# Quartered load and split of the second input-projection unit, an earlier first projection on the tensor engine, and a reordered entry into the feed-forward loop

A Trainium2 kernel in raw Bass, reviewed for correctness before it was run.

## The reference

~~~python
import math
import jax, jax.numpy as jnp
from jax import lax
import numpy as np
D_MODEL = 1024
BATCH = 1
SEQ = 256
DEPTH = 1
ATTN_WIDTH = D_MODEL // 2
N_ATTN_HEADS = 8
HEAD_DIM = ATTN_WIDTH // N_ATTN_HEADS
LRU_WIDTH = D_MODEL - ATTN_WIDTH
N_LRU_BLOCKS = 8
LRU_BLOCK = LRU_WIDTH // N_LRU_BLOCKS
CONV_WIDTH = 4
LRU_C = 8.0
MOBA_BLOCK = 256
MOBA_TOPK = 3
Q_CHUNK = 16
D_FF = 4 * D_MODEL
IN_WIDTH = 3 * ATTN_WIDTH + 2 * LRU_WIDTH
LN_EPS = 1e-5
DEEPNORM_ALPHA = (2.0 * DEPTH) ** 0.25
DEEPNORM_BETA = (8.0 * DEPTH) ** -0.25
NEG_INF = -1e30
kernel_name = "hymba_moba_rglru_deepnorm_layer"
def layer_norm(x, g, b):
    xf = x.astype(jnp.float32)
    mu = jnp.mean(xf, axis=-1, keepdims=True)
    var = jnp.mean(jnp.square(xf - mu), axis=-1, keepdims=True)
    y = (xf - mu) * lax.rsqrt(var + LN_EPS) * g.astype(jnp.float32) + b.astype(jnp.float32)
    return y.astype(x.dtype)
def alibi_slopes(n_heads):
    h = jnp.arange(1, n_heads + 1, dtype=jnp.float32)
    return jnp.exp2(-8.0 * h / n_heads)
def moba_attention(q, k, v):
    B, S, H, Dh = q.shape
    nb = -(-S // MOBA_BLOCK)
    sp = nb * MOBA_BLOCK
    pad = sp - S
    def prep(t):
        t = jnp.pad(t, ((0, 0), (0, pad), (0, 0), (0, 0)))
        return t.transpose(0, 2, 1, 3)
    q, k, v = prep(q), prep(k), prep(v)
    kb = k.reshape(B, H, nb, MOBA_BLOCK, Dh)
    vb = v.reshape(B, H, nb, MOBA_BLOCK, Dh)
    n_chunks = sp // Q_CHUNK
    topk = min(MOBA_TOPK, nb - 1)
    q_blk = jnp.arange(sp) // MOBA_BLOCK
    if topk > 0:
        k_mean = jnp.mean(kb.astype(jnp.float32), axis=3)
        gate = jnp.einsum('bhtd,bhnd->bhtn', q.astype(jnp.float32), k_mean)
        fully_past = jnp.arange(nb)[None, :] < q_blk[:, None]
        gate = jnp.where(fully_past, gate, NEG_INF)
        _, sel = lax.top_k(gate, topk)
        sel = sel.astype(jnp.int32)
    else:
        sel = jnp.zeros((B, H, sp, 0), jnp.int32)
    sel_c = sel.reshape(B, H, n_chunks, Q_CHUNK, topk).transpose(2, 0, 1, 3, 4)
    q_c = q.reshape(B, H, n_chunks, Q_CHUNK, Dh).transpose(2, 0, 1, 3, 4)
    slopes = alibi_slopes(H)[None, :, None, None]
    bi = jnp.arange(B)[:, None, None, None]
    hi = jnp.arange(H)[None, :, None, None]
    key_off = jnp.arange(MOBA_BLOCK)
    scale = Dh ** -0.5
    def chunk_fn(args):
        c, qc, selc = args
        t = c * Q_CHUNK + jnp.arange(Q_CHUNK)
        own = (c * Q_CHUNK) // MOBA_BLOCK
        k_own = lax.dynamic_index_in_dim(kb, own, axis=2, keepdims=False)
        v_own = lax.dynamic_index_in_dim(vb, own, axis=2, keepdims=False)
        s_own = own * MOBA_BLOCK + key_off
        lo = jnp.einsum('bhqd,bhcd->bhqc', qc, k_own).astype(jnp.float32) * scale
        lo = lo - slopes * (t[:, None] - s_own[None, :])
        lo = jnp.where(s_own[None, :] <= t[:, None], lo, NEG_INF)
        kg = kb[bi, hi, selc]
        vg = vb[bi, hi, selc]
        s_past = selc[..., None] * MOBA_BLOCK + key_off
        lp = jnp.einsum('bhqd,bhqkcd->bhqkc', qc, kg).astype(jnp.float32) * scale
        lp = lp - slopes[..., None] * (t[:, None, None] - s_past)
        lp = jnp.where((selc < own)[..., None], lp, NEG_INF)
        n_past = topk * MOBA_BLOCK
        lp = lp.reshape(B, H, Q_CHUNK, n_past)
        p = jax.nn.softmax(jnp.concatenate([lp, lo], axis=-1), axis=-1).astype(v.dtype)
        out = jnp.einsum('bhqn,bhqnd->bhqd', p[..., :n_past],
                         vg.reshape(B, H, Q_CHUNK, n_past, Dh))
        out = out + jnp.einsum('bhqc,bhcd->bhqd', p[..., n_past:], v_own)
        return out
    out = lax.map(chunk_fn, (jnp.arange(n_chunks, dtype=jnp.int32), q_c, sel_c))
    out = out.transpose(1, 0, 3, 2, 4).reshape(B, sp, H * Dh)
    return out[:, :S]
def causal_depthwise_conv(x, w, b):
    S = x.shape[1]
    xp = jnp.pad(x, ((0, 0), (CONV_WIDTH - 1, 0), (0, 0)))
    y = b
    for kk in range(CONV_WIDTH):
        y = y + xp[:, kk:kk + S] * w[kk]
    return y
def block_diag_linear(x, w, b):
    xb = x.reshape(x.shape[0], x.shape[1], N_LRU_BLOCKS, LRU_BLOCK)
    y = jnp.einsum('bsnd,nde->bsne', xb, w).reshape(x.shape)
    return y + b
def rg_lru(x, w_rg, b_rg, w_ig, b_ig, lam):
    xf = x.astype(jnp.float32)
    r = jax.nn.sigmoid(block_diag_linear(x, w_rg, b_rg).astype(jnp.float32))
    i = jax.nn.sigmoid(block_diag_linear(x, w_ig, b_ig).astype(jnp.float32))
    log_a = -LRU_C * r * jax.nn.softplus(-lam.astype(jnp.float32))
    a = jnp.exp(log_a)
    u = jnp.sqrt(-jnp.expm1(2.0 * log_a)) * (i * xf)
    def combine(left, right):
        a1, b1 = left
        a2, b2 = right
        return a1 * a2, a2 * b1 + b2
    _, h = lax.associative_scan(combine, (a, u), axis=1)
    return h.astype(x.dtype)
def setup_inputs(seed: int = 0) -> dict:
    key = jax.random.key(seed)
    ks = jax.random.split(key, 20)
    f32 = jnp.float32
    L = DEPTH
    w_in = jax.random.normal(ks[1], (L, D_MODEL, IN_WIDTH), f32) * D_MODEL ** -0.5
    w_in = w_in.at[:, :, 2 * ATTN_WIDTH:3 * ATTN_WIDTH].multiply(DEEPNORM_BETA)
    conv_w = jax.random.normal(ks[2], (L, CONV_WIDTH, LRU_WIDTH), f32) * CONV_WIDTH ** -0.5
    conv_b = 0.02 * jax.random.normal(ks[3], (L, LRU_WIDTH), f32)
    w_rg = jax.random.normal(ks[4], (L, N_LRU_BLOCKS, LRU_BLOCK, LRU_BLOCK), f32) * LRU_BLOCK ** -0.5
    b_rg = 0.02 * jax.random.normal(ks[5], (L, LRU_WIDTH), f32)
    w_ig = jax.random.normal(ks[6], (L, N_LRU_BLOCKS, LRU_BLOCK, LRU_BLOCK), f32) * LRU_BLOCK ** -0.5
    b_ig = 0.02 * jax.random.normal(ks[7], (L, LRU_WIDTH), f32)
    a_c = jax.random.uniform(ks[8], (L, LRU_WIDTH), f32, 0.9, 0.999)
    a0 = a_c ** (1.0 / LRU_C)
    lru_lambda = jnp.log(a0) - jnp.log1p(-a0)
    w_out = jax.random.normal(ks[9], (L, D_MODEL, D_MODEL), f32) * D_MODEL ** -0.5 * DEEPNORM_BETA
    ln1_g = 1.0 + 0.02 * jax.random.normal(ks[10], (L, D_MODEL), f32)
    ln1_b = 0.02 * jax.random.normal(ks[11], (L, D_MODEL), f32)
    w_up = jax.random.normal(ks[12], (L, D_MODEL, D_FF), f32) * D_MODEL ** -0.5 * DEEPNORM_BETA
    b_up = 0.02 * jax.random.normal(ks[13], (L, D_FF), f32)
    w_down = jax.random.normal(ks[14], (L, D_FF, D_MODEL), f32) * D_FF ** -0.5 * DEEPNORM_BETA
    b_down = 0.02 * jax.random.normal(ks[15], (L, D_MODEL), f32)
    ln2_g = 1.0 + 0.02 * jax.random.normal(ks[16], (L, D_MODEL), f32)
    ln2_b = 0.02 * jax.random.normal(ks[17], (L, D_MODEL), f32)
    x = jax.random.normal(ks[0], (BATCH, SEQ, D_MODEL), f32)
    return {"x": x, "w_in": w_in, "conv_w": conv_w, "conv_b": conv_b,
            "w_rg": w_rg, "b_rg": b_rg, "w_ig": w_ig, "b_ig": b_ig,
            "lru_lambda": lru_lambda, "w_out": w_out, "ln1_g": ln1_g, "ln1_b": ln1_b,
            "w_up": w_up, "b_up": b_up, "w_down": w_down, "b_down": b_down,
            "ln2_g": ln2_g, "ln2_b": ln2_b}
def reference(x, w_in, conv_w, conv_b, w_rg, b_rg, w_ig, b_ig, lru_lambda, w_out,
              ln1_g, ln1_b, w_up, b_up, w_down, b_down, ln2_g, ln2_b):
    B, S, _ = x.shape
    for l in range(DEPTH):
        proj = jnp.einsum('bsd,de->bse', x, w_in[l])
        q, k, v, xr, gr = jnp.split(
            proj, [ATTN_WIDTH, 2 * ATTN_WIDTH, 3 * ATTN_WIDTH, 3 * ATTN_WIDTH + LRU_WIDTH], axis=-1)
        hs = (B, S, N_ATTN_HEADS, HEAD_DIM)
        attn = moba_attention(q.reshape(hs), k.reshape(hs), v.reshape(hs))
        xr = causal_depthwise_conv(xr, conv_w[l], conv_b[l])
        lru = rg_lru(xr, w_rg[l], b_rg[l], w_ig[l], b_ig[l], lru_lambda[l]) * jax.nn.gelu(gr)
        mix = jnp.einsum('bse,ed->bsd', jnp.concatenate([attn, lru], axis=-1), w_out[l])
        x = layer_norm(DEEPNORM_ALPHA * x + mix, ln1_g[l], ln1_b[l])
        h = jnp.square(jax.nn.relu(jnp.einsum('bsd,df->bsf', x, w_up[l]) + b_up[l]))
        h = jnp.einsum('bsf,fd->bsd', h, w_down[l]) + b_down[l]
        x = layer_norm(DEEPNORM_ALPHA * x + h, ln2_g[l], ln2_b[l])
    return x
_drawn_inputs = setup_inputs
def setup_inputs(seed=0):
    import zlib
    import numpy as np
    out = dict(_drawn_inputs(seed))
    spreads = {}
    factors = {'conv_b': 3.399,
     'b_rg': 64.0,
     'b_ig': 49.807,
     'ln1_g': 8.094,
     'ln1_b': 7.996,
     'b_up': 7.023,
     'b_down': 55.553,
     'ln2_g': 23.304,
     'ln2_b': 23.485}
    for name, (base, spread) in spreads.items():
        noise = np.random.default_rng([zlib.crc32(name.encode()), seed]).standard_normal(out[name].shape)
        drawn = base * np.exp(spread * noise) if base else spread * noise
        out[name] = __import__('jax').numpy.asarray(drawn.astype(out[name].dtype))
    for name, factor in factors.items():
        out[name] = (out[name] * factor).astype(out[name].dtype)
    return out
~~~

## The kernel before

This version passed the check below.

Parts that the change does not touch are left out, as marked.

~~~python
from contextlib import ExitStack
import concourse.bass as bass
from concourse import mybir
F32 = mybir.dt.float32
F32R = mybir.dt.float32r
ACT = mybir.ActivationFunctionType
ALU = mybir.AluOpType
AX = mybir.AxisListType
P = 128
BANK = 512
RING = 4
UNIT = 2048
NEG = -1e30
WARM = 14
LN_EPS = 1e-5
def hybrid_layer(nc, x, w_in, conv_w, conv_b, w_rg, b_rg, w_ig, b_ig, lru_lambda, w_out,
                 ln1_g, ln1_b, w_up, b_up, w_down, b_down, ln2_g, ln2_b, out):
    _, SEQ, D = x.shape
    DEPTH = w_in.shape[0]
    ST = SEQ // P
    KT = D // P
    LRU_W = conv_w.shape[2]
    JT = LRU_W // P
    TAPS = conv_w.shape[1]
    ATT_W = D - LRU_W
    BLK = w_rg.shape[2]
    HEADS = 8
    DH = ATT_W // HEADS
    FF = w_up.shape[2]
    GROUPS = FF // 512
    FG = 4
    HALF = 512
    ALPHA = (2.0 * DEPTH) ** 0.25
    SCALE = DH ** -0.5
    SLOPES = [2.0 ** (-8.0 * (h + 1) / HEADS) for h in range(HEADS)]
    assert DEPTH == 1 and ST == 2 and KT == 8 and JT == 4 and ATT_W == 512 and GROUPS == 8 and TAPS == 4
    K0, V0, XR0, GR0 = ATT_W, 2 * ATT_W, 3 * ATT_W, 3 * ATT_W + LRU_W
    UNIT_COLS = [XR0, XR0 + 256, GR0, GR0 + 256, V0, V0 + 256, K0, 0, K0 + 256, 256]
    TILES = ([("xr", j) for j in range(4)] + [("gr", j) for j in range(4)]
             + [("v", j) for j in range(4)] + [("k", 0), ("k", 1), ("q", 0), ("q", 1)]
             + [("k", 2), ("k", 3), ("q", 2), ("q", 3)])
    N_IN = len(UNIT_COLS)
    N_OUT0 = N_IN
    N_UP0 = N_OUT0 + 4
    OUT_ROWS = [ATT_W, ATT_W + 256, 0, 256]
    def unit_u(g):
        return 4 * g + 12
    def unit_d(g):
        return 4 * g + 18
    LAST_D = 4 * (GROUPS - 1) + 16
    C_CW, C_CB, C_BR, C_BI, C_LAM, C_BUP = 0, 16, 20, 24, 28, 32
    N_PAR = C_BUP + FF // P
    with ExitStack() as ctx:
        def sb(name, shape, dt=F32):
            return ctx.enter_context(nc.sbuf_tensor(name, shape, dt))
        def sem(name):
            return ctx.enter_context(nc.semaphore(name))
# ... lines 58 to 70 left out
        XRP = SEQ + TAPS - 1
# ... lines 72 to 85 left out
        NB = 3 * P
# ... lines 87 to 90 left out
        gate_w = att[:, :, :].rearrange("p a b -> p (a b)")[:, 0:2 * JT * P].rearrange(
            "p (g j c) -> p g j c", g=2, j=JT)
        o_nat = sb("o_nat", [P, ST, 256])
        alibi = sb("alibi", [P, NB])
        ident = sb("ident", [P, P])
        rows = sb("rows", [N_PAR, P])
        par = sb("par", [P, N_PAR])
        sp = sb("sp", [P, 10, 4])
        maxes = sb("maxes", [P, 2 * HEADS])
        sums = sb("sums", [P, 2, ST, 4])
        rsums = sb("rsums", [P, 2, ST, 4])
        stats = sb("stats", [P, ST, 2, 6])
        mv = sb("mv", [P, ST, 4])
        eps = sb("eps", [P, 1])
        bank = [ctx.enter_context(nc.psum_tensor(f"bank{n}", [P, BANK], F32)) for n in range(8)]
        x_in = [sem(f"x_in{n}") for n in range(2)]
        first_in = [sem(f"first_in{q}") for q in range(4)]
        first_hi, first_lo = sem("first_hi"), sem("first_lo")
        raw_in = [sem(f"raw_in{n}") for n in range(RING)]
        par_in, ln1_in, ln2_in, gw_in = sem("par_in"), sem("ln1_in"), sem("ln2_in"), sem("gw_in")
        out_done = sem("out_done")
        const_ok = sem("const_ok")
        pool_step = sem("pool_step")
        hi_ok, lo_ok = sem("hi_ok"), sem("lo_ok")
        par_t, par_ok, sp_z, sp_step, sp_ok = (sem("par_t"), sem("par_ok"), sem("sp_z"), sem("sp_step"),
                                               sem("sp_ok"))
        xt_t, xt_hi_ok, xt_lo_ok = sem("xt_t"), sem("xt_hi_ok"), sem("xt_lo_ok")
        proj_ok, proj_out = sem("proj_ok"), sem("proj_out")
        conv_step, conv_ok = sem("conv_step"), sem("conv_ok")
        gates_ok, gates_out = sem("gates_ok"), sem("gates_out")
        tanh_ok, decay_ok, decay2_ok = sem("tanh_ok"), sem("decay_ok"), sem("decay2_ok")
        root2_ok, root_ok, ix_ok, u_ok = sem("root2_ok"), sem("root_ok"), sem("ix_ok"), sem("u_ok")
        scan_ok, lru_ok, lru_hi, lru_lo = sem("scan_ok"), sem("lru_ok"), sem("lru_hi"), sem("lru_lo")
        score_ok, logit_ok, max_ok, prob_ok = sem("score_ok"), sem("logit_ok"), sem("max_ok"), sem("prob_ok")
        max_half = sem("max_half")
        pt_ok, pt_out, pv_ok = sem("pt_ok"), sem("pt_out"), sem("pv_ok")
        rsum_ok, norm_ok, ot_ok, ot_hi, ot_lo = (sem("rsum_ok"), sem("norm_ok"), sem("ot_ok"), sem("ot_hi"),
                                                 sem("ot_lo"))
        mix_ok, mix_part, res_ok, ln_step = sem("mix_ok"), sem("mix_part"), sem("res_ok"), sem("ln_step")
        mv_ok, dev_ok, rdev_ok, x1_ok = sem("mv_ok"), sem("dev_ok"), sem("rdev_ok"), sem("x1_ok")
        up_ok, relu_ok, sq_ok, hhi_ok, hlo_ok = (sem("up_ok"), sem("relu_ok"), sem("sq_ok"), sem("hhi_ok"),
                                                 sem("hlo_ok"))
        rows_ok, rows_out, turned = sem("rows_ok"), sem("rows_out"), sem("turned")
        down_ok, res2_ok, y_ok, out_ok = sem("down_ok"), sem("res2_ok"), sem("y_ok"), sem("out_ok")
        w_in_k = w_in[0].rearrange("(k p) c -> p k c", p=P)
        w_up_k = w_up[0].rearrange("(k p) c -> p k c", p=P)
        w_out_k = w_out[0].rearrange("(k p) c -> p k c", p=P)
        w_dn_k = w_down[0].rearrange("(k p) c -> p k c", p=P)
        def cols8(ring, slot):
            return ring[:, slot, :].rearrange("p (k c) -> p k c", k=8)
        def rows2(ring, slot):
            return ring[:, slot, :].rearrange("p (k c) -> p k c", k=2)
        block = ctx.enter_context(nc.Block())
        @block.sync
        def _(sp_e):
            def load_params():
                for c, v in ((C_CW, conv_w), (C_CB, conv_b), (C_BR, b_rg), (C_BI, b_ig), (C_LAM, lru_lambda),
                             (C_BUP, b_up)):
                    src = (v.rearrange("l t (j p) -> (l t j) p", p=P) if len(v.shape) == 3
                           else v.rearrange("l (j p) -> (l j) p", p=P))
                    sp_e.dma_start(rows[c:c + src.shape[0], :], src).then_inc(par_in, 16)
            for half in range(2):
                c = slice(half * HALF, (half + 1) * HALF)
                sp_e.dma_start(xs[:, :, c], x[0].rearrange("(s p) d -> p s d", p=P)[:, :, c]).then_inc(x_in[half], 16)
                for q in range(2 * half, 2 * half + 2):
                    k = slice(2 * q, 2 * q + 2)
                    sp_e.dma_start(cols8(w_raw, 0)[:, k, :],
                                   w_in_k[:, k, UNIT_COLS[0]:UNIT_COLS[0] + 256]).then_inc(first_in[q], 16)
            for n, c in enumerate(UNIT_COLS):
                if n == 0:
                    continue
                if n == 2:
                    load_params()
                if n >= RING:
                    sp_e.wait_ge(lo_ok, n - RING + 1)
                sp_e.dma_start(cols8(w_raw, n % RING), w_in_k[:, :, c:c + 256]).then_inc(raw_in[n % RING], 16)
            for m, r in enumerate(OUT_ROWS):
                n = N_OUT0 + m
                sp_e.wait_ge(lo_ok, n - RING + 1)
                sp_e.dma_start(rows2(w_raw, n % RING),
                               w_out_k[:, r // P:r // P + 2, :]).then_inc(raw_in[n % RING], 16)
            def load_up(g, n):
                for m in range(2):
                    slot = (2 if isinstance(g, int) and g == 0 else 0) + m
                    sp_e.wait_ge(lo_ok, n + m - RING + 1)
                    sp_e.dma_start(cols8(w_raw, slot),
                                   w_up_k[:, :, bass.ds(g * 512 + m * 256, 256)]).then_inc(raw_in[slot], 16)
            def load_down(g, n, slot=2):
                for m in range(2):
                    sp_e.wait_ge(lo_ok, n + m - RING + 1)
                    sp_e.dma_start(rows2(w_raw, slot + m),
                                   w_dn_k[:, bass.ds(g * 4 + 2 * m, 2), :]).then_inc(raw_in[slot + m], 16)
            load_up(0, N_UP0)
            load_up(1, N_UP0 + 2)
# ... lines 185 to 189 left out
            for s in range(ST):
                for n in range(2):
                    sp_e.wait_ge(out_ok, 2 * s + n + 1)
                    sp_e.dma_start(out[0, s * P:(s + 1) * P, n * HALF:(n + 1) * HALF],
                                   xs[:, s, n * HALF:(n + 1) * HALF]).then_inc(out_done, 16)
            sp_e.wait_ge(out_done, 16 * 2 * ST)
        @block.gpsimd
        def _(pool):
            nc.gpsimd.memset(ident[:], 0.0).then_inc(pool_step, 1)
            pool.wait_ge(pool_step, 1)
            nc.gpsimd.affine_select(out=ident[:], in_=ident[:], compare_op=ALU.not_equal, fill=1.0, base=0,
# ... lines 201 to 204 left out
            pool.wait_ge(pool_step, 2)
            pool.wait_ge(lo_ok, 1)
            for n, w in enumerate((w_rg, w_ig)):
                blocks = w[0].rearrange("(j h) e f -> h e j f", h=2)
# ... lines 209 to 218 left out
            nc.gpsimd.affine_select(out=alibi[:, P:NB], in_=alibi[:, P:NB], compare_op=ALU.is_ge, fill=NEG,
                                    base=P, pattern=[[-1, 2 * P]], channel_multiplier=1).then_inc(const_ok, 1)
            pool.wait_ge(lo_ok, 5)
            for n, v in enumerate((ln1_g, ln1_b)):
                pool.dma_start(ln1[:, n, :], v[0:1, :].to_broadcast([P, D])).then_inc(ln1_in, 16)
# ... lines 224 to 227 left out
        def _(pe):
            def mm3(dst, a_hi, a_lo, b_hi, b_lo, start, stop):
                pe.matmul(dst, a_hi, b_hi, start=start, stop=False)
                pe.matmul(dst, a_hi, b_lo, start=False, stop=False)
                return pe.matmul(dst, a_lo, b_hi, start=False, stop=stop)
            def transpose_x(s, half, to):
                for q in range(4):
                    c = (4 * half + q) * P
                    t = pe.transpose(to[:, q * P:(q + 1) * P], xs[:, s, c:c + P], ident[:])
                t.then_inc(xt_t, 1)
            pe.wait_ge(const_ok, 1)
            for n in range(WARM):
                pe.transpose(bank[0][:, 0:P], ident[:], ident[:])
            for half in range(2):
                pe.wait_ge(x_in[half], 16)
                for s in range(ST):
                    transpose_x(s, half, bank[4 + 2 * half + s])
            def first_unit():
                hi, lo = cols8(w_hi, 0), cols8(w_lo, 0)
                for q in range(4):
                    pe.wait_ge(xt_lo_ok, 2 + 2 * (q // 2))
                    if q < 3:
                        pe.wait_ge(first_lo, q + 1)
                    else:
                        pe.wait_ge(lo_ok, 1)
                    for n in range(2):
                        c = slice(n * P, (n + 1) * P)
                        for k in range(2 * q, 2 * q + 2):
                            i = mm3(bank[n][:, 0:256], hi[:, k, c], lo[:, k, c], xt_hi[:, k, :], xt_lo[:, k, :],
                                    k == 0, k == KT - 1)
                        if q == 3:
                            i.then_inc(proj_ok, 1)
            def proj(n):
                kind, j = TILES[n]
                u = n // 2
                slot = u % RING
                hi, lo = cols8(w_hi, slot), cols8(w_lo, slot)
                dst = bank[n % 3][:, 0:256]
                pe.wait_ge(lo_ok, u + 1)
                if n >= 3:
                    pe.wait_ge(proj_out, n - 2)
                for k in range(KT):
                    first, last = k == 0, k == KT - 1
                    if kind == "v":
                        s = slice((n % 2) * P, (n % 2 + 1) * P)
                        i = mm3(dst, xt_hi[:, k, s], xt_lo[:, k, s], hi[:, k, :], lo[:, k, :], first, last)
                    else:
                        c = slice((n % 2) * P, (n % 2 + 1) * P)
                        i = mm3(dst, hi[:, k, c], lo[:, k, c], xt_hi[:, k, :], xt_lo[:, k, :], first, last)
                i.then_inc(proj_ok, 1)
            def gates():
                pe.wait_ge(gw_in, 4 * 16)
# ... lines 280 to 285 left out
            def scores(h):
                b, j, r = bank[4 + h % 2], h // 2, slice(DH * (h % 2), DH * (h % 2) + DH)
                if h == 0:
                    pe.wait_ge(gates_out, 2 * JT)
                pe.wait_ge(proj_out, (15, 16, 19, 20)[j])
                if h >= 2:
                    pe.wait_ge(logit_ok, h - 1)
# ... lines 293 to 322 left out
            def mix(s, n, part):
                units = {0: (10, 11), 1: (12,), 2: (13,)}[part]
                rows_at = {0: 4, 1: 0, 2: 2}[part]
                if part == 0:
                    pe.wait_ge(lru_lo, 1)
                    pe.wait_ge(proj_out, 20)
                    if s == 1 and n == 1:
                        pe.wait_ge(ot_lo, 1)
                else:
                    pe.wait_ge(ot_lo, part)
                for a, u in enumerate(units):
                    pe.wait_ge(lo_ok, u + 1)
                    for b in range(2):
                        k = rows_at + 2 * a + b
                        c = slice(n * HALF, (n + 1) * HALF)
                        i = mm3(bank[2 * s + n][:, :], cat_hi[:, k, s * P:(s + 1) * P],
                                cat_lo[:, k, s * P:(s + 1) * P], rows2(w_hi, u % RING)[:, b, c],
                                rows2(w_lo, u % RING)[:, b, c], k == 4, k == 3)
                if part == 2:
                    i.then_inc(mix_ok, 1)
                elif s == 1 and n == 1:
                    i.then_inc(mix_part, 1)
            first_unit()
            proj(2)
            pe.wait_ge(par_in, 6 * 16)
            pe.transpose(bank[3][:, 0:N_PAR], rows[:, :], ident[0:N_PAR, 0:N_PAR]).then_inc(par_t, 1)
            for n in range(3, 7):
                proj(n)
            gates()
            for n in range(7, 16):
                proj(n)
            pe.wait_ge(const_ok, 5)
            scores(0)
            scores(1)
            proj(16)
            turn_prob(0)
            scores(2)
            proj(17)
            values(0)
            turn_prob(1)
            scores(3)
            proj(18)
            values(1)
            turn_prob(2)
            proj(19)
            values(2)
            turn_prob(3)
# ... lines 370 to 395 left out
            for half in range(2):
                pe.wait_ge(x1_ok, half + 1)
                transpose_x(0, half, bank[6 + half])
            mix(1, 1, 2)
            def up(g, n, par2):
                for m in range(2):
                    hi, lo = cols8(w_hi, m), cols8(w_lo, m)
                    pe.wait_ge(lo_ok, n + m + 1)
                    pe.wait_ge(relu_ok, 4 * g - 6 + 2 * m)
                    for f in range(2):
# ... lines 406 to 410 left out
            def up_rows(g, s):
                base, n0 = (2, N_UP0) if g == 0 else (0, N_UP0 + 2)
                for m in range(2):
                    hi, lo = (u14_hi, u14_lo) if n0 + m == N_UP0 else (cols8(w_hi, base + m), cols8(w_lo, base + m))
                    pe.wait_ge(lo_ok, n0 + m + 1)
                    for k in range(KT):
                        i = mm3(bank[2 * s + g][:, m * 256:(m + 1) * 256], xt_hi[:, k, s * P:(s + 1) * P],
                                xt_lo[:, k, s * P:(s + 1) * P], hi[:, k, :], lo[:, k, :], k == 0, k == KT - 1)
                    i.then_inc(rows_ok, 1)
            def turn_rows(nth, g, s):
                pe.wait_ge(rows_out, nth + 1)
                for f in range(FG):
                    b = bank[4 + 2 * g + f // 2]
                    a = (f % 2) * SEQ + s * P
                    i = pe.transpose(b[:, a:a + P], h_rows[:, nth % 2, f * P:(f + 1) * P], ident[:])
                    if s == 1 and f % 2 == 1:
                        i.then_inc(up_ok, 1)
                    elif f == FG - 1:
                        i.then_inc(turned, 1)
            def down(g, par2, first=False, last=False):
                slot = 0 if last else 2
                pe.wait_ge(hlo_ok, 2 * g + 2)
                for s in range(ST):
                    if first and s == 1:
                        turn_rows(3, 1, 1)
                    for n in range(2):
                        c = slice(n * HALF, (n + 1) * HALF)
                        for f in range(FG):
                            if s == 0 and n == 0 and f % 2 == 0:
                                pe.wait_ge(lo_ok, (LAST_D if last else unit_d(g)) + f // 2 + 1)
                            i = mm3(bank[2 * s + n][:, :], ht_hi[:, par2, f, s * P:(s + 1) * P],
                                    ht_lo[:, par2, f, s * P:(s + 1) * P], rows2(w_hi, slot + f // 2)[:, f % 2, c],
                                    rows2(w_lo, slot + f // 2)[:, f % 2, c], first and f == 0, last and f == FG - 1)
                        if last:
                            i.then_inc(y_ok, 1)
                if not last:
# ... lines 447 to 449 left out
            up_rows(1, 0)
            for half in range(2):
                pe.wait_ge(x1_ok, 2 + half + 1)
                transpose_x(1, half, bank[4 + half])
            pe.wait_ge(xt_lo_ok, 8)
            turn_rows(0, 0, 0)
            up_rows(0, 1)
            turn_rows(1, 1, 0)
            turn_rows(2, 0, 1)
            up_rows(1, 1)
            pe.wait_ge(rows_out, 3)
            down(0, 0, first=True)
            with pe.Fori(1, GROUPS - 1, 2) as g:
                for q in range(2):
                    up(g + q + 1, unit_u(g + q + 1), q)
                    down(g + q, 1 - q)
            down(GROUPS - 1, 1, last=True)
        @block.scalar
        def _(act):
            A = nc.scalar.activation
            def x_hi(n, s, half, src):
                act.wait_ge(xt_t, n + 1)
                nc.scalar.copy(xt_hi[:, 4 * half:4 * half + 4, s * P:(s + 1) * P],
                               src[:, :].rearrange("p (k c) -> p k c", k=4)).then_inc(xt_hi_ok, 1)
            def unit_hi(slot, nth, user, uses):
                if isinstance(slot, int) and slot == 0:
                    nth = nth - 1
                act.wait_ge(raw_in[slot], 16 * nth)
                if user is not None:
                    act.wait_ge(user, uses)
                nc.scalar.copy(w_hi[:, slot, :], w_raw[:, slot, :]).then_inc(hi_ok, 1)
            def first_hi_part(q):
                k = slice(2 * q, 2 * q + 2)
                act.wait_ge(first_in[q], 16)
                nc.scalar.copy(cols8(w_hi, 0)[:, k, :], cols8(w_raw, 0)[:, k, :]).then_inc(
                    first_hi if q < 3 else hi_ok, 1)
            def u_hi(n):
                if n < RING:
                    user, uses = None, 0
                elif n < RING + N_IN:
                    user, uses = proj_ok, 2 * (n - RING + 1)
                else:
                    user, uses = ((mix_part, 1), (mix_part, 2), (mix_ok, 4))[n - N_UP0 - 1]
                unit_hi(n % RING, n // RING + 1, user, uses)
            def proj_evict(n):
                kind, j = TILES[n]
                src = bank[n % 3][:, 0:256]
                act.wait_ge(proj_ok, n + 1)
                if kind == "xr":
                    i = nc.scalar.copy(xrp[:, j, TAPS - 1:], src)
                elif kind == "gr":
                    i = A(gelu[:, j * SEQ:(j + 1) * SEQ], src, ACT.Gelu_apprx_tanh)
                elif kind == "v":
                    i = nc.scalar.copy(vs[:, j % 2, (j // 2) * 256:(j // 2 + 1) * 256], src)
                elif kind == "k":
                    i = nc.scalar.copy(kt[:, j, :], src)
                else:
                    i = nc.scalar.mul(qt[:, j, :], src, SCALE)
                i.then_inc(proj_out, 1)
            def exps(h):
                act.wait_ge(max_ok, h + 1)
                for s, c in ((0, slice(0, P)), (1, slice(P, NB))):
                    A(prob[:, h % 2, c], prob[:, h % 2, c], ACT.Exp, bias=maxes[:, 2 * h + s:2 * h + s + 1],
                      accum_out=sums[:, h // 4, s, h % 4:h % 4 + 1]).then_inc(prob_ok, 1)
            def out_hi(part):
                b = bank[3] if part == 0 else bank[7]
                act.wait_ge(ot_ok, part + 1)
                nc.scalar.copy(cat_hi[:, 2 * part:2 * part + 2, :],
                               b[:, :].rearrange("p (k c) -> p k c", k=2)).then_inc(ot_hi, 1)
            for half in range(2):
                for s in range(ST):
                    x_hi(2 * half + s, s, half, bank[4 + 2 * half + s])
                first_hi_part(2 * half)
                first_hi_part(2 * half + 1)
            u_hi(1)
            u_hi(2)
            act.wait_ge(const_ok, 2)
            proj_evict(0)
            u_hi(3)
            proj_evict(1)
            u_hi(4)
            act.wait_ge(sp_step, 2)
            A(sp[:, 1, :], sp[:, 0, :], ACT.Exp, scale=-1.0).then_inc(sp_z, 1)
            for n in range(2, 8):
                proj_evict(n)
                if n % 2:
                    u_hi(n // 2 + 4)
            for j in range(JT):
                act.wait_ge(gates_ok, j + 1)
                for n, (dst, c) in enumerate(((gate_r, C_BR), (gate_i, C_BI))):
                    A(dst[:, j * SEQ:(j + 1) * SEQ], bank[3 + j][:, n * SEQ:(n + 1) * SEQ], ACT.Sigmoid,
# ... lines 541 to 543 left out
            u_hi(8)
            act.wait_ge(sp_ok, 2)
            act.wait_ge(gates_out, 2 * JT)
            act.wait_ge(conv_ok, JT)
            for j in range(JT):
                c = slice(j * SEQ, (j + 1) * SEQ)
# ... lines 550 to 553 left out
            proj_evict(10)
            act.wait_ge(decay_ok, JT)
            act.wait_ge(tanh_ok, JT)
            A(gate_r, decay, ACT.Square).then_inc(decay2_ok, 1)
            proj_evict(11)
            u_hi(9)
            act.wait_ge(root2_ok, 1)
            A(root, root, ACT.Sqrt).then_inc(root_ok, 1)
            proj_evict(12)
# ... lines 563 to 566 left out
            exps(1)
            act.wait_ge(lru_ok, 1)
            nc.scalar.copy(cat_hi[:, 4:8, :], gelu.rearrange("p (k c) -> p k c", k=4)).then_inc(lru_hi, 1)
            proj_evict(16)
            u_hi(10)
# ... lines 572 to 583 left out
            out_hi(0)
            act.wait_ge(raw_in[2], 16 * 4)
            nc.scalar.copy(u14_hi, cols8(w_raw, 2)).then_inc(hi_ok, 1)
            out_hi(1)
            def deviation(i, s):
                act.wait_ge(mv_ok, i + 1)
                A(mv[:, s, 2:3], mv[:, s, 1:2], ACT.Sqrt, bias=eps[:]).then_inc(dev_ok, 1)
            deviation(0, 0)
            u_hi(15)
            x_hi(4, 0, 0, bank[6])
            x_hi(5, 0, 1, bank[7])
            u_hi(16)
            u_hi(17)
            act.wait_ge(ln2_in, 3 * 16)
            def rows_evict(nth, g, s):
                act.wait_ge(rows_ok, 2 * nth + 2)
                if nth == 2:
                    act.wait_ge(turned, 1)
                elif nth == 3:
                    act.wait_ge(turned, 2)
                nc.scalar.copy(h_rows[:, nth % 2, :], bank[2 * s + g][:, :]).then_inc(rows_out, 1)
            rows_evict(0, 0, 0)
            deviation(1, 1)
            rows_evict(1, 1, 0)
            x_hi(6, 1, 0, bank[4])
            x_hi(7, 1, 1, bank[5])
            unit_hi(2, 5, mix_part, 1)
            rows_evict(2, 0, 1)
            unit_hi(3, 5, rows_ok, 6)
            def hidden(g, par2, m):
                pe_pair = 2 * g + m
                act.wait_ge(up_ok, pe_pair + 1)
                if not (isinstance(g, int) and g == 0):
                    act.wait_ge(hlo_ok, pe_pair - 1)
                for f in range(2):
                    A(relu_h[:, m, f * SEQ:(f + 1) * SEQ], bank[4 + 2 * par2 + m][:, f * SEQ:(f + 1) * SEQ],
                      ACT.Relu, bias=par[:, bass.ds(C_BUP + 4 * g + 2 * m + f, 1)]).then_inc(relu_ok, 1)
                act.wait_ge(relu_ok, 2 * pe_pair + 2)
                A(ht_hi[:, par2, 2 * m:2 * m + 2, :], relu_h[:, m, :].rearrange("p (k c) -> p k c", k=2),
                  ACT.Square).then_inc(hhi_ok, 1)
            def down_hi(g):
                for m in range(2):
                    unit_hi(2 + m, g + 5, down_ok, g)
            hidden(0, 0, 0)
            hidden(0, 0, 1)
            rows_evict(3, 1, 1)
            with act.Fori(1, GROUPS - 1, 2) as g:
                for q in range(2):
                    for m in range(2):
                        hidden(g + q, 1 - q, m)
                        unit_hi(m, g + q + 5, up_ok, 2 * (g + q) + m + 1)
                    down_hi(g + q)
            hidden(GROUPS - 1, 1, 0)
            hidden(GROUPS - 1, 1, 1)
            for m in range(2):
                unit_hi(m, GROUPS + 4, up_ok, 2 * (GROUPS - 1) + m + 1)
            deviation(2, 0)
            deviation(3, 1)
        @block.vector
        def _(dve):
            V = nc.vector
            def x_lo(n, s, half, src):
                dst = (slice(None), slice(4 * half, 4 * half + 4), slice(s * P, (s + 1) * P))
                dve.wait_ge(xt_hi_ok, n + 1)
                V.tensor_tensor(xt_lo[dst], src[:, :].rearrange("p (k c) -> p k c", k=4),
                                xt_hi[dst].bitcast(F32), ALU.subtract).then_inc(xt_lo_ok, 1)
            def unit_lo(n, slot):
                dve.wait_ge(hi_ok, n + 1)
                V.tensor_tensor(w_lo[:, slot, :], w_raw[:, slot, :], w_hi[:, slot, :].bitcast(F32),
                                ALU.subtract).then_inc(lo_ok, 1)
            def u_lo(n):
                unit_lo(n, n % RING)
            steps = [0]
            def step(i):
                steps[0] += 1
                i.then_inc(sp_step, 1)
                dve.wait_ge(sp_step, steps[0])
            def first_lo_part(q):
                k = slice(2 * q, 2 * q + 2)
                if q < 3:
                    dve.wait_ge(first_hi, q + 1)
                else:
                    dve.wait_ge(hi_ok, 1)
                V.tensor_tensor(cols8(w_lo, 0)[:, k, :], cols8(w_raw, 0)[:, k, :],
                                cols8(w_hi, 0)[:, k, :].bitcast(F32), ALU.subtract).then_inc(
                    first_lo if q < 3 else lo_ok, 1)
            for half in range(2):
                for s in range(ST):
                    x_lo(2 * half + s, s, half, bank[4 + 2 * half + s])
                first_lo_part(2 * half)
                first_lo_part(2 * half + 1)
            u_lo(1)
            u_lo(2)
            dve.wait_ge(par_t, 1)
            V.tensor_copy(par[:], bank[3][:, 0:N_PAR]).then_inc(par_ok, 1)
            dve.wait_ge(par_ok, 1)
            lam = par[:, C_LAM:C_LAM + 4]
            step(V.tensor_scalar(sp[:, 2, :], lam, -1.0, None, ALU.mult))
            step(V.tensor_tensor(sp[:, 0, :], lam, sp[:, 2, :], ALU.max))
            def conv(j):
                dst = xc[:, j * SEQ:(j + 1) * SEQ]
                dve.wait_ge(proj_out, j + 1)
                V.tensor_scalar(dst, xrp[:, j, 0:SEQ], par[:, C_CW + j:C_CW + j + 1],
                                par[:, C_CB + j:C_CB + j + 1], ALU.mult, ALU.add).then_inc(conv_step, 1)
                for t in range(1, TAPS):
                    dve.wait_ge(conv_step, 3 * j + t)
                    c = C_CW + JT * t + j
                    V.scalar_tensor_tensor(dst, xrp[:, j, t:t + SEQ], par[:, c:c + 1], dst, ALU.mult,
                                           ALU.add).then_inc(conv_ok if t == TAPS - 1 else conv_step, 1)
            dve.wait_ge(const_ok, 2)
            conv(0)
# ... lines 695 to 732 left out
            def lru_split():
                dve.wait_ge(lru_hi, 1)
                V.tensor_tensor(cat_lo[:, 4:8, :], gelu.rearrange("p (k c) -> p k c", k=4),
                                cat_hi[:, 4:8, :].bitcast(F32), ALU.subtract).then_inc(lru_lo, 1)
            def logits(h):
                dve.wait_ge(score_ok, h + 1)
# ... lines 739 to 762 left out
            def out_lo(part):
                b = bank[3] if part == 0 else bank[7]
                dve.wait_ge(ot_hi, part + 1)
                V.tensor_tensor(cat_lo[:, 2 * part:2 * part + 2, :], b[:, :].rearrange("p (k c) -> p k c", k=2),
                                cat_hi[:, 2 * part:2 * part + 2, :].bitcast(F32), ALU.subtract).then_inc(ot_lo, 1)
            dve.wait_ge(const_ok, 5)
            logits(0)
# ... lines 770 to 791 left out
            normalise(1)
            dve.wait_ge(hi_ok, N_UP0 + 1)
            V.tensor_tensor(u14_lo, cols8(w_raw, 2), u14_hi.bitcast(F32), ALU.subtract).then_inc(lo_ok, 1)
            out_lo(1)
            def layer_norm(i, s, gain, shift, residual, done):
# ... lines 797 to 802 left out
                for n in range(2):
                    c = slice(n * HALF, (n + 1) * HALF)
                    if n == 0:
                        dve.wait_ge(mv_ok, i + 1)
                    V.scalar_tensor_tensor(xs[:, s, c], xs[:, s, c], mv[:, s, 0:1], gain[:, c], ALU.subtract,
                                           ALU.mult).then_inc(ln_step, 1)
                    if n == 0:
# ... lines 810 to 815 left out
            def ln1_of(s):
                def residual(n):
                    c = slice(n * HALF, (n + 1) * HALF)
                    dve.wait_ge(mix_ok, 2 * s + n + 1)
                    V.scalar_tensor_tensor(xs[:, s, c], xs[:, s, c], ALPHA, bank[2 * s + n][:, :], ALU.mult,
                                           ALU.add).then_inc(res_ok, 1)
                layer_norm(s, s, ln1[:, 0, :], ln1[:, 1, :], residual, x1_ok)
            dve.wait_ge(ln1_in, 2 * 16)
            ln1_of(0)
            x_lo(4, 0, 0, bank[6])
            x_lo(5, 0, 1, bank[7])
            u_lo(15)
            u_lo(16)
            u_lo(17)
            ln1_of(1)
            x_lo(6, 1, 0, bank[4])
            x_lo(7, 1, 1, bank[5])
            unit_lo(unit_d(0), 2)
            dve.wait_ge(ln2_in, 3 * 16)
            for s in range(ST):
                V.scalar_tensor_tensor(xs[:, s, :], xs[:, s, :], ALPHA, b_dn, ALU.mult, ALU.add).then_inc(res2_ok, 1)
            def hidden(g, par2, m):
                pair = 2 * g + m
                dve.wait_ge(relu_ok, 2 * pair + 2)
                V.tensor_tensor(sq_h[:, m, :], relu_h[:, m, :], relu_h[:, m, :], ALU.mult).then_inc(sq_ok, 1)
                dve.wait_ge(sq_ok, pair + 1)
                dve.wait_ge(hhi_ok, pair + 1)
                V.tensor_tensor(ht_lo[:, par2, 2 * m:2 * m + 2, :], sq_h[:, m, :].rearrange("p (k c) -> p k c", k=2),
                                ht_hi[:, par2, 2 * m:2 * m + 2, :].bitcast(F32), ALU.subtract).then_inc(hlo_ok, 1)
            def down_lo(g):
                for m in range(2):
                    unit_lo(unit_d(g) + m, 2 + m)
            unit_lo(unit_d(0) + 1, 3)
            hidden(0, 0, 0)
            hidden(0, 0, 1)
            with dve.Fori(1, GROUPS - 1, 2) as g:
                for q in range(2):
                    for m in range(2):
                        hidden(g + q, 1 - q, m)
                        unit_lo(unit_u(g + q + 1) + m, m)
                    down_lo(g + q)
            hidden(GROUPS - 1, 1, 0)
            hidden(GROUPS - 1, 1, 1)
            for m in range(2):
                unit_lo(LAST_D + m, m)
            dve.wait_ge(res2_ok, ST)
            for s in range(ST):
                def residual(n, s=s):
                    c = slice(n * HALF, (n + 1) * HALF)
                    dve.wait_ge(y_ok, 2 * s + n + 1)
                    V.tensor_tensor(xs[:, s, c], xs[:, s, c], bank[2 * s + n][:, :], ALU.add).then_inc(res_ok, 1)
                layer_norm(2 + s, s, ln2[:, 0, :], ln2[:, 1, :], residual, out_ok)
_INS = ["x", "w_in", "conv_w", "conv_b", "w_rg", "b_rg", "w_ig", "b_ig", "lru_lambda", "w_out",
        "ln1_g", "ln1_b", "w_up", "b_up", "w_down", "b_down", "ln2_g", "ln2_b"]
def kernel(**inputs):
# ... lines 871 to 876 left out
    for name in _INS:
        a = _np.ascontiguousarray(inputs[name])
        arrays[f"in_{name}_dram"] = a
        args.append(nc.dram_tensor(f"in_{name}_dram", a.shape, _mybir.dt.from_np(a.dtype), kind="ExternalInput").ap())
    out = nc.dram_tensor("out_dram", inputs["x"].shape, _mybir.dt.float32, kind="ExternalOutput").ap()
# ... lines 882 to 885 left out
~~~

## The change

The change shortens the start of the kernel by streaming weight unit 1 in quarters, as unit 0 already was. The tensor engine begins the first projection quarter as soon as the first half of x is transposed, and a few extra warm-up transposes bridge the wait. At the feed-forward entry, the last row transpose runs after the first output tile of the first down projection. The split of the second down-weight half moves behind the first hidden tiles, and the split of up-weight unit 15 moves ahead of the x splits. The arithmetic is meant to stay the same.

~~~diff
--- before.py
+++ after.py
@@ -10,8 +10,9 @@
 BANK = 512
 RING = 4
 UNIT = 2048
 NEG = -1e30
+WARM_MORE = 6
 WARM = 14
 LN_EPS = 1e-5
 def hybrid_layer(nc, x, w_in, conv_w, conv_b, w_rg, b_rg, w_ig, b_ig, lru_lambda, w_out,
                  ln1_g, ln1_b, w_up, b_up, w_down, b_down, ln2_g, ln2_b, out):
@@ -103,9 +104,9 @@
         mv = sb("mv", [P, ST, 4])
         eps = sb("eps", [P, 1])
         bank = [ctx.enter_context(nc.psum_tensor(f"bank{n}", [P, BANK], F32)) for n in range(8)]
         x_in = [sem(f"x_in{n}") for n in range(2)]
-        first_in = [sem(f"first_in{q}") for q in range(4)]
+        first_in = [sem(f"first_in{q}") for q in range(2 * 4)]
         first_hi, first_lo = sem("first_hi"), sem("first_lo")
         raw_in = [sem(f"raw_in{n}") for n in range(RING)]
         par_in, ln1_in, ln2_in, gw_in = sem("par_in"), sem("ln1_in"), sem("ln2_in"), sem("gw_in")
         out_done = sem("out_done")
@@ -148,17 +149,21 @@
                              (C_BUP, b_up)):
                     src = (v.rearrange("l t (j p) -> (l t j) p", p=P) if len(v.shape) == 3
                            else v.rearrange("l (j p) -> (l j) p", p=P))
                     sp_e.dma_start(rows[c:c + src.shape[0], :], src).then_inc(par_in, 16)
+            def load_quarter(u, q):
+                k = slice(2 * q, 2 * q + 2)
+                sp_e.dma_start(cols8(w_raw, u)[:, k, :],
+                               w_in_k[:, k, UNIT_COLS[u]:UNIT_COLS[u] + 256]).then_inc(first_in[4 * u + q], 16)
             for half in range(2):
                 c = slice(half * HALF, (half + 1) * HALF)
                 sp_e.dma_start(xs[:, :, c], x[0].rearrange("(s p) d -> p s d", p=P)[:, :, c]).then_inc(x_in[half], 16)
                 for q in range(2 * half, 2 * half + 2):
-                    k = slice(2 * q, 2 * q + 2)
-                    sp_e.dma_start(cols8(w_raw, 0)[:, k, :],
-                                   w_in_k[:, k, UNIT_COLS[0]:UNIT_COLS[0] + 256]).then_inc(first_in[q], 16)
+                    load_quarter(0, q)
+            for q in range(4):
+                load_quarter(1, q)
             for n, c in enumerate(UNIT_COLS):
-                if n == 0:
+                if n < 2:
                     continue
                 if n == 2:
                     load_params()
                 if n >= RING:
@@ -237,27 +242,25 @@
                 t.then_inc(xt_t, 1)
             pe.wait_ge(const_ok, 1)
             for n in range(WARM):
                 pe.transpose(bank[0][:, 0:P], ident[:], ident[:])
-            for half in range(2):
-                pe.wait_ge(x_in[half], 16)
-                for s in range(ST):
-                    transpose_x(s, half, bank[4 + 2 * half + s])
-            def first_unit():
-                hi, lo = cols8(w_hi, 0), cols8(w_lo, 0)
-                for q in range(4):
+            def first_quarter(u, q):
+                hi, lo = cols8(w_hi, u), cols8(w_lo, u)
+                if u == 0:
                     pe.wait_ge(xt_lo_ok, 2 + 2 * (q // 2))
-                    if q < 3:
-                        pe.wait_ge(first_lo, q + 1)
-                    else:
-                        pe.wait_ge(lo_ok, 1)
-                    for n in range(2):
-                        c = slice(n * P, (n + 1) * P)
-                        for k in range(2 * q, 2 * q + 2):
-                            i = mm3(bank[n][:, 0:256], hi[:, k, c], lo[:, k, c], xt_hi[:, k, :], xt_lo[:, k, :],
-                                    k == 0, k == KT - 1)
-                        if q == 3:
-                            i.then_inc(proj_ok, 1)
+                if q < 3:
+                    pe.wait_ge(first_lo, 3 * u + q + 1)
+                else:
+                    pe.wait_ge(lo_ok, u + 1)
+                for n in range(2 * u, 2 * u + 2):
+                    c = slice((n % 2) * P, (n % 2 + 1) * P)
+                    if n == 3 and q == 0:
+                        pe.wait_ge(proj_out, 1)
+                    for k in range(2 * q, 2 * q + 2):
+                        i = mm3(bank[n % 3][:, 0:256], hi[:, k, c], lo[:, k, c], xt_hi[:, k, :], xt_lo[:, k, :],
+                                k == 0, k == KT - 1)
+                    if q == 3:
+                        i.then_inc(proj_ok, 1)
             def proj(n):
                 kind, j = TILES[n]
                 u = n // 2
                 slot = u % RING
@@ -341,13 +344,23 @@
                 if part == 2:
                     i.then_inc(mix_ok, 1)
                 elif s == 1 and n == 1:
                     i.then_inc(mix_part, 1)
-            first_unit()
-            proj(2)
+            for half in range(2):
+                pe.wait_ge(x_in[half], 16)
+                for s in range(ST):
+                    transpose_x(s, half, bank[4 + 2 * half + s])
+                if half == 0:
+                    for n in range(WARM_MORE):
+                        pe.transpose(bank[0][:, 0:P], ident[:], ident[:])
+                    first_quarter(0, 0)
+            for q in range(1, 4):
+                first_quarter(0, q)
+            for q in range(4):
+                first_quarter(1, q)
             pe.wait_ge(par_in, 6 * 16)
             pe.transpose(bank[3][:, 0:N_PAR], rows[:, :], ident[0:N_PAR, 0:N_PAR]).then_inc(par_t, 1)
-            for n in range(3, 7):
+            for n in range(4, 7):
                 proj(n)
             gates()
             for n in range(7, 16):
                 proj(n)
@@ -430,11 +443,11 @@
             def down(g, par2, first=False, last=False):
                 slot = 0 if last else 2
                 pe.wait_ge(hlo_ok, 2 * g + 2)
                 for s in range(ST):
-                    if first and s == 1:
-                        turn_rows(3, 1, 1)
                     for n in range(2):
+                        if first and s == 0 and n == 1:
+                            turn_rows(3, 1, 1)
                         c = slice(n * HALF, (n + 1) * HALF)
                         for f in range(FG):
                             if s == 0 and n == 0 and f % 2 == 0:
                                 pe.wait_ge(lo_ok, (LAST_D if last else unit_d(g)) + f // 2 + 1)
@@ -471,18 +484,18 @@
                 act.wait_ge(xt_t, n + 1)
                 nc.scalar.copy(xt_hi[:, 4 * half:4 * half + 4, s * P:(s + 1) * P],
                                src[:, :].rearrange("p (k c) -> p k c", k=4)).then_inc(xt_hi_ok, 1)
             def unit_hi(slot, nth, user, uses):
-                if isinstance(slot, int) and slot == 0:
+                if slot < 2:
                     nth = nth - 1
                 act.wait_ge(raw_in[slot], 16 * nth)
                 if user is not None:
                     act.wait_ge(user, uses)
                 nc.scalar.copy(w_hi[:, slot, :], w_raw[:, slot, :]).then_inc(hi_ok, 1)
-            def first_hi_part(q):
+            def first_hi_part(u, q):
                 k = slice(2 * q, 2 * q + 2)
-                act.wait_ge(first_in[q], 16)
-                nc.scalar.copy(cols8(w_hi, 0)[:, k, :], cols8(w_raw, 0)[:, k, :]).then_inc(
+                act.wait_ge(first_in[4 * u + q], 16)
+                nc.scalar.copy(cols8(w_hi, u)[:, k, :], cols8(w_raw, u)[:, k, :]).then_inc(
                     first_hi if q < 3 else hi_ok, 1)
             def u_hi(n):
                 if n < RING:
                     user, uses = None, 0
@@ -518,11 +531,12 @@
                                b[:, :].rearrange("p (k c) -> p k c", k=2)).then_inc(ot_hi, 1)
             for half in range(2):
                 for s in range(ST):
                     x_hi(2 * half + s, s, half, bank[4 + 2 * half + s])
-                first_hi_part(2 * half)
-                first_hi_part(2 * half + 1)
-            u_hi(1)
+                first_hi_part(0, 2 * half)
+                first_hi_part(0, 2 * half + 1)
+            for q in range(4):
+                first_hi_part(1, q)
             u_hi(2)
             act.wait_ge(const_ok, 2)
             proj_evict(0)
             u_hi(3)
@@ -608,9 +622,8 @@
             x_hi(6, 1, 0, bank[4])
             x_hi(7, 1, 1, bank[5])
             unit_hi(2, 5, mix_part, 1)
             rows_evict(2, 0, 1)
-            unit_hi(3, 5, rows_ok, 6)
             def hidden(g, par2, m):
                 pe_pair = 2 * g + m
                 act.wait_ge(up_ok, pe_pair + 1)
                 if not (isinstance(g, int) and g == 0):
@@ -625,8 +638,9 @@
                 for m in range(2):
                     unit_hi(2 + m, g + 5, down_ok, g)
             hidden(0, 0, 0)
             hidden(0, 0, 1)
+            unit_hi(3, 5, rows_ok, 6)
             rows_evict(3, 1, 1)
             with act.Fori(1, GROUPS - 1, 2) as g:
                 for q in range(2):
                     for m in range(2):
@@ -657,23 +671,24 @@
             def step(i):
                 steps[0] += 1
                 i.then_inc(sp_step, 1)
                 dve.wait_ge(sp_step, steps[0])
-            def first_lo_part(q):
+            def first_lo_part(u, q):
                 k = slice(2 * q, 2 * q + 2)
                 if q < 3:
-                    dve.wait_ge(first_hi, q + 1)
+                    dve.wait_ge(first_hi, 3 * u + q + 1)
                 else:
-                    dve.wait_ge(hi_ok, 1)
-                V.tensor_tensor(cols8(w_lo, 0)[:, k, :], cols8(w_raw, 0)[:, k, :],
-                                cols8(w_hi, 0)[:, k, :].bitcast(F32), ALU.subtract).then_inc(
+                    dve.wait_ge(hi_ok, u + 1)
+                V.tensor_tensor(cols8(w_lo, u)[:, k, :], cols8(w_raw, u)[:, k, :],
+                                cols8(w_hi, u)[:, k, :].bitcast(F32), ALU.subtract).then_inc(
                     first_lo if q < 3 else lo_ok, 1)
             for half in range(2):
                 for s in range(ST):
                     x_lo(2 * half + s, s, half, bank[4 + 2 * half + s])
-                first_lo_part(2 * half)
-                first_lo_part(2 * half + 1)
-            u_lo(1)
+                first_lo_part(0, 2 * half)
+                first_lo_part(0, 2 * half + 1)
+            for q in range(4):
+                first_lo_part(1, q)
             u_lo(2)
             dve.wait_ge(par_t, 1)
             V.tensor_copy(par[:], bank[3][:, 0:N_PAR]).then_inc(par_ok, 1)
             dve.wait_ge(par_ok, 1)
@@ -821,11 +836,11 @@
                                            ALU.add).then_inc(res_ok, 1)
                 layer_norm(s, s, ln1[:, 0, :], ln1[:, 1, :], residual, x1_ok)
             dve.wait_ge(ln1_in, 2 * 16)
             ln1_of(0)
+            u_lo(15)
             x_lo(4, 0, 0, bank[6])
             x_lo(5, 0, 1, bank[7])
-            u_lo(15)
             u_lo(16)
             u_lo(17)
             ln1_of(1)
             x_lo(6, 1, 0, bank[4])
@@ -844,11 +859,11 @@
                                 ht_hi[:, par2, 2 * m:2 * m + 2, :].bitcast(F32), ALU.subtract).then_inc(hlo_ok, 1)
             def down_lo(g):
                 for m in range(2):
                     unit_lo(unit_d(g) + m, 2 + m)
-            unit_lo(unit_d(0) + 1, 3)
             hidden(0, 0, 0)
             hidden(0, 0, 1)
+            unit_lo(unit_d(0) + 1, 3)
             with dve.Fori(1, GROUPS - 1, 2) as g:
                 for q in range(2):
                     for m in range(2):
                         hidden(g + q, 1 - q, m)
~~~

## The check

The check is the build for the chip, then a run in the instruction-level simulator with its race detector on. The run must end, and the outputs must be finite and agree with the reference within bounds. The ways it can end:

A. it passes
B. a data race: two accesses to the same memory (SBUF, PSUM or DRAM) that nothing orders, a PSUM bank conflict among them
C. a semaphore race: a wait that different increments can meet, or an increment or clear that is not ordered with a wait and can change what the wait sees
D. deadlock or hang: instructions wait on each other for ever, whether the build finds the cycle, the simulator stops, or the run times out
E. NaN or inf turns up in an output or on the way
F. wrong values: finite, but they differ from the reference by more than the check allows
G. a read of memory that was never written or still holds another tile's data, or an access out of bounds
H. the build refuses the kernel: no space, an operand or instruction that the hardware rules do not allow, or a check of the builder such as low-precision accumulation
I. the chip stops the program with an error

## The review, before the run

**Ring counts for slot 1 (highest risk).** Unit 1 now signals `first_in[4..7]`, so `raw_in[1]` starts counting at unit 5. `if slot < 2: nth = nth - 1` covers this.
- Units 5, 9, 13 and 17 wait for 16·1 to 16·4.
- The loop's `g + q + 5` gives 6..11, so 5..10 after the subtraction. The tail's `GROUPS + 4` gives 11, and 4 + 6 + 1 = 11 loads.
- Every `slot` is a Python int, including inside `Fori`. Slots 2 and 3 are unchanged.

**Quarter semaphores.** ACT posts `first_hi` 1..3 for unit 0 and 4..6 for unit 1; DVE waits for `3 * u + q + 1`. `first_lo` mirrors this towards PE. The last quarter uses `hi_ok`/`lo_ok` at `u + 1`, so both stay in unit order. Each of the eight DMAs has its own semaphore.

**Reuse of slot 1.** The unit 5 load waits for `lo_ok` 2, posted by the last DVE quarter. `u_hi(5)` waits for `proj_ok` 4, which follows PE's wait for `lo_ok` 2. Safe for `w_raw`, `w_hi` and `w_lo`.

**PSUM at the start.** Tiles 0..3 use banks 0, 1, 2, 0. Tile 3 restarts bank 0 only after `pe.wait_ge(proj_out, 1)`. Tile 4 in bank 1 waits for `proj_out` 2. The `WARM_MORE` transposes hit bank 0 before `start` at `k == 0`. The second-half x transposes go to banks 6 and 7 while groups are open in 0 and 1, so no zero region is shared. `proj_ok` still rises in tile order 1..4.

**Deadlock at the start.**
- PE now places `first_quarter(0, 0)` before the second-half transposes. It needs `xt_lo_ok` 2 and `first_lo` 1.
- ACT and DVE produce both before `x_hi(2)` and `x_lo(2)`, the first steps that need those transposes.
- Tile 3 needs `proj_evict(0)`. ACT reaches it through unit 1 quarters, `u_hi(2)` and `const_ok` 2, none of which waits for later PE work.
- The parameter transpose moves behind tile 3. ACT waits for its result only at `sp_step` 2, after `proj_evict(0)` and `proj_evict(1)`.

**Missing x wait for unit 1.** The `u == 0` condition is harmless: PE already waited for `xt_lo_ok` 4 in `first_quarter(0, 2)`.

**`u_lo(15)` before `x_lo(4)`.** It needs `hi_ok` 16. ACT posts that in `u_hi(15)`, already ahead of `x_hi(4)`, so DVE gains no new dependency. `lo_ok` order is unchanged.

**Second down half.** On ACT, `unit_hi(3, 5, rows_ok, 6)` now follows both `hidden(0, 0, …)` calls; on DVE, `unit_lo(unit_d(0) + 1, 3)` does the same. Increments remain 20th on `hi_ok` and `lo_ok`. `down(0)` first needs `hlo_ok` 2, then `lo_ok` 19 and 20; ACT and DVE reach all three without waiting for that down projection. Old slot 3 data was last read by `up_rows(0, 1)`, covered by `rows_ok` 6.

**`turn_rows(3, 1, 1)` inside `down` (least trusted place).**
- It waits for `rows_out` 4. `rows_evict(3, 1, 1)` needs `rows_ok` 8 and `turned` 2, both posted before `down(0)` begins, and the preceding `unit_hi(3, …)` needs nothing from `down`. No cycle.
- Before it, only bank 0 is overwritten, and its rows were evicted under `rows_out` 3. Bank 3 is written at `s == 1`, still after `rows_out` 4.
- The transposes fill banks 6 and 7; ACT's `hidden(0, …)` reads 4 and 5.
- Earlier `up_ok` 3 and 4 let ACT start group 1 sooner. It writes parity 1 of `ht_hi`, whose last reader is `up_rows(0, 1)`, and `w_hi` slots 0 and 1, whose last reader is `up_rows(1, 1)`; both are already done. `down(0)` reads parity 0 and slots 2 and 3. Slots 2 and 3 are refilled only under `down_ok`.
- `relu_h` reuse is held by `hlo_ok` at `pe_pair - 1`.

**Build and numerics.** Four more semaphores fit in the 256 on the core, of which some are reserved, and no SBUF is added. The k order of every accumulation is kept, so values should not move.

Chances: A 94%, B 1.5%, C 0.5%, D 2%, E 0.3%, F 0.7%, G 0.3%, H 0.5%, I 0.2%.

Forecast: A.

## The result

The version passed the check.

## Which parts matter

Each of these was run through the same check:

- the change without its part at lines 481 to 524 (from `def first_hi_part(q):`) of the kernel before: failed with a data race ("RaceCondition: Single-core race (core 0) / READ(w_raw) without proper synchronization with prior op WRITE(w_raw) that updates first_in4 to 16, but this READ only waited on first_in4 >= 0. The prior op is SDMA packets on HWDGE queue of SP (qSPDynamicHW) engines 0,1,2,3,4,5,6,7,8,9,10,11,12,13,14,15 (#6 on engine 0). / Prior Instruction I-58 :  SP DMACopy out=[dt.float32@w_raw_set+2048:[[8192, 128], [256, 2], [1, 256]]] in=[dt.float32@in_w_in_dram_set+1792:[[2560, 128], [327680, 2], [1, 256]]] queue=qSPDynamicHW mode=Copy oob_is_err=True cce_op=AluOpType.b")

## Why

The run with a part left out covers one place, ACT's share of the quartered unit 1. The other points below rest on the code.

**Arrival of unit 1.** The sync engine loads unit 1 in four DMAs on `first_in[4 * u + q]`, that is 4 to 7, and never posts `raw_in[1]` for it. ACT must wait on these semaphores instead, which it does quarter by quarter with `act.wait_ge(first_in[4 * u + q], 16)`.

The run without lines 481 to 524 shows what happens otherwise. That range leaves out the new `first_hi_part(u, q)` and its calls, so `u_hi(1)` returns, while `if slot < 2:` in `unit_hi` stays. `u_hi(1)` passes `nth` 1, which becomes 0, and `act.wait_ge(raw_in[slot], 16 * nth)` becomes a wait for 0.

The check then reported a READ of `w_raw` that "only waited on first_in4 >= 0". The prior write has offset 2048, which is slot 1 with `UNIT = 2048`, and source column 1792, which is `UNIT_COLS[1]` (1536 + 256). So it is quarter 0 of unit 1. The printed text does not name the reader; the code points to ACT's copy. That variant also posts `first_hi` only three times, while DVE waits for 4, so a hang would be expected behind the race (not seen: the run reports only the race).

**Later trips of slot 1.** Units 5, 9, 13 and 17 wait for 16, 32, 48 and 64 on `raw_in[1]`. The loop's `g + q + 5` runs 6 to 11 and waits for 5 to 10 loads; the tail waits for 11. Without the subtraction ACT would wait one load too many and could hang (not run).

**Bank 0 between tiles 0 and 3.** `if n == 3 and q == 0:` leads to `pe.wait_ge(proj_out, 1)`, so tile 3 restarts bank 0 after ACT has evicted tile 0. Without it, PE could write the bank while ACT reads it (not run).

**Early first quarter.** PE now runs `first_quarter(0, 0)` before the second-half x transposes. It waits for `xt_lo_ok` 2 and `first_lo` 1. ACT and DVE post what these need before `x_hi(2)` and `x_lo(2)`, the first steps that need those transposes. No cycle forms.

**Row transpose inside `down`.** `turn_rows(3, 1, 1)` runs before the second output tile at `s == 0` and waits for `rows_out` 4. In ACT's order, `unit_hi(3, 5, rows_ok, 6)` comes first and then `rows_evict(3, 1, 1)`, which needs `rows_ok` 8 and `turned` 2. PE posts all of these before entering `down`. The tile that runs first writes bank 0, evicted by `rows_out` 1. Banks 1 and 2 are covered by `pe.wait_ge(rows_out, 3)`. `down` writes bank 3 only after `rows_out` 4.

**Second half of the first down unit.** ACT and DVE both move unit 19 behind `hidden(0, 0, 1)`. It stays the 20th increment of `hi_ok` and `lo_ok`, so the counted waits keep their meaning. The last reader of the old slot 3 data, `up_rows(0, 1)`, is covered by `rows_ok` 6. Moving it past another unit's split on one engine only would pair counts with the wrong unit (not run).

The evidence does not settle which of the other parts are needed for the check, nor whether the change saves time.

## On a chip

The pass says nothing about speed on a chip: the Trainium skill's page "TensorE: Matmul & The Clock Gate" describes a free-running activity window, so whether `WARM_MORE = 6` keeps the array warm needs a measurement. How the float32r hi and lo splits round on silicon rests on nothing shown.

## The review in hindsight

The forecast of A was right. The step nearest to the only failing run was the slot 1 ring count: "Unit 1 now signals `first_in[4..7]`, so `raw_in[1]` starts counting at unit 5", followed by the counts through the loop and the tail. With the paragraph on the quarter semaphores, it bears on the place where that run broke, though the review does not name ACT's wait on `first_in[4 * u + q]`.

One point is left unsaid. The review showed that the subtraction fits units 5 and later, but did not say that it gives a wait for 0 if unit 1 goes through `unit_hi`. That is why the subtraction and the new ACT quarters must come together, and the run with the ACT part left out raced there.

It also headed the ring counts "highest risk" and then named `turn_rows(3, 1, 1)` as the least trusted place. No run shown tests that second place alone. Its argument there holds by the code, though it does not name banks 1 and 2, which `rows_out` 3 covers.

## What to carry to other kernels

When one load of a ring moves to its own semaphores, recount the ring's semaphore from its first remaining load to the last trip, and check that nothing still reaches the generic wait for the moved load. A corrected count can turn that wait into a wait for 0, which never blocks; the run that kept ACT's old `first_hi_part` and `u_hi(1)` beside the new `if slot < 2:` failed with a race on exactly that data. Change the loader and every engine that consumes the data together.
